# A change to a kernel

A Trainium2 kernel in Tile. Each change is traced through the code before it is run; then its result is given, and at the end why.

## The inputs

From the reference program:

~~~python
D_MODEL = 1024
BATCH = 1
SEQ = 1024
DEPTH = 1
CHUNK = 64
Q_BLOCK = 128
N_HEADS_A = 8
NOPE_DIM = 64
ROPE_DIM = 32
V_DIM_A = 64
Q_LORA = 384
KV_LORA = 256
N_HEADS_B = 8
HEAD_DIM_B = 64
WIDTH_A = N_HEADS_A * V_DIM_A
WIDTH_B = N_HEADS_B * HEAD_DIM_B
ROPE_THETA = 10000.0
EPS = 1e-6
SPLITS = (Q_LORA, KV_LORA, ROPE_DIM, WIDTH_A, WIDTH_B, WIDTH_B, WIDTH_B,
          N_HEADS_B, WIDTH_B, D_MODEL, D_MODEL)
D_IN = sum(SPLITS)
kernel_name = "hybrid_mla_fox_gated_block"
_drawn_inputs = setup_inputs
def setup_inputs(seed: int = 0) -> dict:
    key = jax.random.key(seed)
    ks = jax.random.split(key, 24)
    f32 = jnp.float32
    nrm = lambda k, shape, s: jax.random.normal(k, shape, f32) * s
    gain = lambda k, n: 1.0 + 0.05 * jax.random.normal(k, (DEPTH, n), f32)
    x = jax.random.normal(ks[0], (BATCH, SEQ, D_MODEL), f32)
    c = jax.random.normal(ks[1], (BATCH, D_MODEL), f32)
    offset = jax.random.randint(ks[2], (BATCH, 1), 0, 4096, dtype=jnp.int32)
    positions = offset + jnp.arange(SEQ, dtype=jnp.int32)[None, :]
    return {
        "x": x,
        "c": c,
        "positions": positions,
        "w_ada": nrm(ks[3], (DEPTH, D_MODEL, 3 * D_MODEL), 0.5 * D_MODEL ** -0.5),
        "b_ada": nrm(ks[4], (DEPTH, 3 * D_MODEL), 0.02),
        "norm_w": gain(ks[5], D_MODEL),
        "w_in": nrm(ks[6], (DEPTH, D_MODEL, D_IN), D_MODEL ** -0.5),
        "b_f": jax.random.uniform(ks[7], (DEPTH, N_HEADS_B), f32, 1.0, 5.0),
        "q_lora_norm_w": gain(ks[8], Q_LORA),
        "kv_lora_norm_w": gain(ks[9], KV_LORA),
        "w_uq": nrm(ks[10], (DEPTH, Q_LORA, N_HEADS_A * (NOPE_DIM + ROPE_DIM)), Q_LORA ** -0.5),
        "w_ukv": nrm(ks[11], (DEPTH, KV_LORA, N_HEADS_A * (NOPE_DIM + V_DIM_A)), KV_LORA ** -0.5),
        "qn_nope_a": gain(ks[12], NOPE_DIM),
        "qn_rope_a": gain(ks[13], ROPE_DIM),
        "kn_nope_a": gain(ks[14], NOPE_DIM),
        "kn_rope_a": gain(ks[15], ROPE_DIM),
        "qn_b": gain(ks[16], HEAD_DIM_B),
        "kn_b": gain(ks[17], HEAD_DIM_B),
        "w_branch_a": nrm(ks[18], (DEPTH, WIDTH_A, D_MODEL), WIDTH_A ** -0.5),
        "w_branch_b": nrm(ks[19], (DEPTH, WIDTH_B, D_MODEL), WIDTH_B ** -0.5),
        "w_out": nrm(ks[20], (DEPTH, D_MODEL, D_MODEL), D_MODEL ** -0.5),
    }
def setup_inputs(seed=0):
    import zlib
    import numpy as np
    out = dict(_drawn_inputs(seed))
    spreads = {}
    factors = {'b_ada': 5.072,
     'norm_w': 4.421,
     'q_lora_norm_w': 8.0,
     'kv_lora_norm_w': 8.0,
     'w_uq': 3.202,
     'qn_nope_a': 8.0,
     'qn_rope_a': 8.0,
     'kn_nope_a': 8.0,
     'kn_rope_a': 8.0,
     'qn_b': 8.0,
     'kn_b': 8.0}
    for name, (base, spread) in spreads.items():
        noise = np.random.default_rng([zlib.crc32(name.encode()), seed]).standard_normal(out[name].shape)
        drawn = base * np.exp(spread * noise) if base else spread * noise
        out[name] = __import__('jax').numpy.asarray(drawn.astype(out[name].dtype))
    for name, factor in factors.items():
        out[name] = (out[name] * factor).astype(out[name].dtype)
    return out
~~~

## The kernel

This version passes the check below. Parts that the changes do not touch are left out, as marked.

~~~python
from collections import deque
from contextlib import ExitStack
import numpy as np
import concourse.bass as bass
import concourse.bacc as bacc
import concourse.tile as tile
from concourse import mybir
from concourse.bass_utils import run_bass_kernel_spmd
F32 = mybir.dt.float32
F32R = mybir.dt.float32r
BF16 = mybir.dt.bfloat16
I32 = mybir.dt.int32
# ... lines 13 to 16 left out
P = 128
S = 1024
D = 1024
KT = 8
ST = 8
H = 8
NL = 6
# ... lines 24 to 26 left out
def _two_pi_parts(bits=7, n=5):
    rest, out = 2.0 * np.pi, []
    for _ in range(n):
# ... lines 30 to 32 left out
        out.append(float(c))
        rest -= c
    return out
class Slots:
    def __init__(self, pool, prefix, count, width):
        self.prefix, self.width, self.n = prefix, width, 0
        self.free, self.held, self.pools = deque(), {}, {}
        self.add(pool, count)
    def add(self, pool, count):
        for _ in range(count):
            tag = f"{self.prefix}{len(self.pools)}"
            self.pools[tag] = pool
            self.free.append(tag)
    def get(self, shape, dtype, name):
        if not self.free:
            raise RuntimeError(f"no slot for {name}: {[str(t.tensor.name) if hasattr(t, "tensor") else tag for t, tag in self.held.values()]}")
        tag = self.free.popleft()
        n = int(np.prod(shape[1:]))
        self.n += 1
        t = self.pools[tag].tile([P, self.width], dtype, tag=tag, name=f"{name}_{tag}_{self.n}")[0:shape[0], 0:n]
        if len(shape) == 3:
            t = t.rearrange("p (a b) -> p a b", a=shape[1])
        elif len(shape) == 4:
            t = t.rearrange("p (a b c) -> p a b c", a=shape[1], b=shape[2])
        self.held[id(t)] = (t, tag)
        return t
    def put(self, *tiles):
        for t in tiles:
            self.free.append(self.held.pop(id(t))[1])
class Net:
# ... lines 63 to 67 left out
    def rsqrt(self, ssq, n, count, tag, between=iter(())):
        nc, pool = self.nc, self.sp
        v, y, a = (pool.tile([P, 32], F32, tag=f"rs_{q}", name=f"{q}_{tag}", bufs=2)[:, 0:n] for q in "vya")
        nc.vector.tensor_scalar(out=v, in0=ssq, scalar1=1.0 / count, scalar2=EPS, op0=ALU.mult, op1=ALU.add)
        nc.vector.tensor_scalar(out=y.bitcast(I32), in0=v.bitcast(I32), scalar1=-0.5, scalar2=float(0x5F3759DF),
                                op0=ALU.mult, op1=ALU.add)
        for _ in range(3):
            next(between, None)
            nc.vector.scalar_tensor_tensor(out=a, in0=y, scalar=-0.5, in1=y, op0=ALU.mult, op1=ALU.mult)
            next(between, None)
# ... lines 78 to 80 left out
    def load_w(self, src, shape, name):
        raw = self.U.get(shape, F32, f"raw_{name}")
        self.nc.sync.dma_start(raw, src)
        return raw
    def split(self, raw, name, scale=None, engine=None):
        nc = self.nc
        engine = engine or nc.vector
        shape = list(raw.shape)
        hi = self.U.get(shape, F32R, f"hi_{name}")
        lo = self.U.get(shape, F32R, f"lo_{name}")
        step = 1 if scale is not None else (shape[1] + 1) // 2
        for a in range(0, shape[1], step):
            ks = slice(a, min(a + step, shape[1]))
            if scale is None:
                nc.scalar.copy(hi[:, ks], raw[:, ks])
                engine.tensor_tensor(out=lo[:, ks], in0=raw[:, ks], in1=hi[:, ks].bitcast(F32), op=ALU.subtract)
            else:
                nc.scalar.activation(hi[:, a], raw[:, a], AF.Copy, scale=scale[:, a:a + 1])
                nc.vector.scalar_tensor_tensor(out=lo[:, a], in0=raw[:, a], scalar=scale[:, a:a + 1],
                                               in1=hi[:, a].bitcast(F32), op0=ALU.mult, op1=ALU.subtract)
        self.U.put(raw)
        return hi, lo
# ... lines 103 to 110 left out
    def transpose(self, out, in_):
        self.pe_time += 107.0
        self.nc.tensor.transpose(out=out, in_=in_, identity=self.ident)
# ... lines 114 to 116 left out
    def fill_to(self, t):
        while self.fill is not None and self.pe_time < t and self.pe_time >= self.fill_from:
            r = next(self.fill, None)
            if r is None:
                self.fill = None
            elif r:
                self.fill_from = self.pe_time + (r if len(self.fbanks) == 1 else 0.0)
    def consts(self):
        nc, t, U = self.nc, self.t, self.U
# ... lines 126 to 139 left out
        self.lq = v[:, 32:35]
# ... lines 141 to 145 left out
        self.bf_row = v[:, 41:49]
        self.b_gate = v[:, 49:57]
        self.b1 = cp.tile([P, KT], F32, name="b1")
# ... lines 149 to 158 left out
    def rope_tables(self):
# ... lines 160 to 192 left out
        for nm, w in (("q", wqs), ("k", wk)):
            tab = Hs.get([P, 2, 256], F32, f"tab{nm}")
            self.tabs.append(tab)
# ... lines 196 to 202 left out
            tabs.append((C, Sn))
        self.tab_q, self.tab_k = tabs
        Hs.put(w1, w2, self.misc_raw)
    def phase0(self):
        nc, t, U, Hs = self.nc, self.t, self.U, self.Hs
        hi, lo = self.hT_hi, self.hT_lo
        xT = self.xT
        xs, wada, cqw = {}, {}, []
# ... lines 211 to 218 left out
        def load_cq(gi):
            cqw.append(self.load_w(t["w_cq"][:, 2 * gi:2 * gi + 2], [P, 2, 424], f"cq{gi}"))
# ... lines 221 to 230 left out
        ssq = self.sp.tile([P, ST], F32, name="xssq")
        def square(st):
            junk = Hs.get([P, 512], F32, f"junk{st}")
            nc.scalar.activation(junk.bitcast(BF16), xs[st], AF.Square, accum_out=ssq[:, st:st + 1])
            Hs.put(junk)
        def scale(pair, between=iter(())):
            a, b = pair
            r = self.rsqrt(ssq[:, a:b + 1], 2, D, f"x{a}", between)
            nc.gpsimd.tensor_scalar(out=xs[a], in0=xs[a], scalar1=r[:, 0:1], scalar2=0.0, op0=ALU.mult, op1=ALU.add)
            nc.vector.tensor_scalar(out=xs[b], in0=xs[b], scalar1=r[:, 1:2], scalar2=None, op0=ALU.mult)
        def warm(n, src):
            for _ in range(n):
                self.transpose(self.warm_bank[:, 0:P], src[:, 0:P])
        pts = {}
        def turn(st, wide):
            if wide:
                pt = self.bank("s", f"xt{st}")
                halves = [pt[:, 0:512], pt[:, 512:1024]]
# ... lines 249 to 251 left out
            for k in range(KT):
# ... lines 253 to 255 left out
        def evac(st, engines):
            cols = slice(st * P, (st + 1) * P)
            for j, e in enumerate(engines):
                src = pts[st][j].rearrange("p (k c) -> p k c", k=4)
                (nc.scalar.copy if e == "a" else nc.vector.tensor_copy)(xT[:, 4 * j:4 * j + 4, cols], src)
# ... lines 261 to 270 left out
        def ada_v(kt):
            w = wada[kt]
            for i, rc in enumerate(shares(kt)[0]):
                x, acc = w[rc // 4][:, rc % 4], parts[kt][:, 0]
                if i == 0:
                    nc.vector.tensor_scalar(out=acc, in0=x, scalar1=col(rc), scalar2=None, op0=ALU.mult)
                else:
                    nc.vector.scalar_tensor_tensor(out=acc, in0=x, scalar=col(rc), in1=acc, op0=ALU.mult, op1=ALU.add)
                yield
        def ada_s(kt):
            w = wada[kt]
            ws = lambda rc: w[rc // 4][:, rc % 4]
            v, sc, pl, _ = shares(kt)
            if v:
                parts[kt] = Hs.get([P, 2, 256], F32, f"acc{kt}")
            for rc in sc:
                nc.scalar.activation(ws(rc), ws(rc), AF.Copy, scale=col(rc))
            for rc in pl:
                nc.gpsimd.tensor_scalar(out=ws(rc), in0=ws(rc), scalar1=col(rc), scalar2=0.0, op0=ALU.mult, op1=ALU.add)
            if len(sc) == 4:
                pair = w[0][:, 2:4]
                nc.gpsimd.tensor_tensor(out=pair, in0=pair, in1=w[1][:, 0:2], op=ALU.add)
            for rc in (sc[1:2] if len(sc) == 4 else sc[1:]) + pl:
                nc.gpsimd.tensor_tensor(out=ws(sc[0]), in0=ws(sc[0]), in1=ws(rc), op=ALU.add)
        def ada_sum(kt, pas=None, rcs=None):
            w = wada[kt]
            v, sc, _, pe = shares(kt)
            if pas is None:
                pa = self.bank("t", f"pada{kt}")
                pas = pa[:, 0:64], pa[:, 64:128]
            pe = pe if rcs is None else rcs
            end = not pe or pe[-1] == shares(kt)[3][-1]
            for j in range(2):
                cs = slice(j * P, (j + 1) * P)
                ops = [(w[rc // 4][:, rc % 4, cs], col(rc).broadcast_to([P, 64])) for rc in pe]
                if v and end:
                    ops.append((parts[kt][:, 0, cs], ones))
                if sc and end:
                    ops.append((w[sc[0] // 4][:, sc[0] % 4, cs], ones))
                for i, (a, b) in enumerate(ops):
                    self.mm(pas[j], a, b, i == 0 and (rcs is None or pe[0] == shares(kt)[3][0]), end and i == len(ops) - 1)
            if not end:
                return
            nc.vector.tensor_scalar(out=gs[:, kt, 0:1], in0=pas[0][:, 0:1], scalar1=self.b_shift[:, kt:kt + 1], scalar2=None,
                                    op0=ALU.add)
            nc.vector.scalar_tensor_tensor(out=gs[:, kt, 1:2], in0=pas[1][:, 0:1], scalar=self.b1[:, kt:kt + 1],
                                           in1=self.nw[:, kt:kt + 1], op0=ALU.add, op1=ALU.mult)
            wada.pop(kt)
            if v:
                Hs.put(parts.pop(kt))
            U.put(*w)
        def modulate(kt, sts=range(NL)):
            c = slice(sts[0] * P, (sts[-1] + 1) * P)
            nc.vector.tensor_scalar(out=xT[:, kt, c], in0=xT[:, kt, c], scalar1=gs[:, kt, 1:2], scalar2=gs[:, kt, 0:1],
                                    op0=ALU.mult, op1=ALU.add)
            nc.scalar.copy(hi[:, kt, c], xT[:, kt, c])
        def low(kt, sts=range(NL)):
            c = slice(sts[0] * P, (sts[-1] + 1) * P)
            nc.vector.tensor_tensor(out=lo[:, kt, c], in0=xT[:, kt, c], in1=hi[:, kt, c].bitcast(F32), op=ALU.subtract)
        def products(kt, sts=range(NL)):
            wh, wl = self.cqw[kt // 2]
            for a, b in ((hi, wh), (hi, wl), (lo, wh)):
                for st in sts:
                    self.mm(banks[st][:, 0:424], a[:, kt, st * P:(st + 1) * P], b[:, kt % 2],
                            kt == 0 and b is wh and a is hi, kt == KT - 1 and a is lo)
        def late(st, wide):
            turn(st, wide)
            m = U.get([P, KT, P], F32, f"xm{st}")
            for k in range(KT):
                nc.vector.tensor_scalar(out=m[:, k], in0=pts[st][k // 4][:, k % 4 * P:(k % 4 + 1) * P],
                                        scalar1=gs[:, k, 1:2], scalar2=gs[:, k, 0:1], op0=ALU.mult, op1=ALU.add)
            cols = slice(st * P, (st + 1) * P)
            nc.scalar.copy(hi[:, :, cols], m)
            nc.vector.tensor_tensor(out=lo[:, :, cols], in0=m, in1=hi[:, :, cols].bitcast(F32), op=ALU.subtract)
            U.put(m)
        self.cqw = []
        self.gs = gs = self.sp.tile([P, KT, 2], F32, name="gs")
        ones = self.ones.broadcast_to([P, 64])
        self.warm_bank = self.bank("f", "warm")
        early = range(4)
        run = lambda gen: [None for _ in gen]
        for st in early:
            square(st)
        warm(26, xs[0])
        scale((0, 1))
        turn(1, False)
        turn(0, True)
        evac(1, "aa")
        ada_s(0)
        v = ada_v(0)
        scale((2, 3), v)
        run(v)
        evac(0, "aa")
        pas = self.bank("o", "pada0_0")[:, 0:64], self.bank("f", "pada0_1")[:, 0:64]
        ada_sum(0, pas)
        turn(3, False)
        turn(2, True)
        evac(3, "dd")
        self.cqw.append(cqw[0])
        wh = U.get([P, 2, 424], F32R, "hi_cq0")
        wl = U.get([P, 2, 424], F32R, "lo_cq0")
        nc.scalar.copy(wh, cqw[0])
        square(4)
        evac(2, "aa")
        accs = [self.bank("s", f"cq_s{i}") for i in range(2)]
        modulate(0, early)
        nc.vector.tensor_tensor(out=wl, in0=cqw[0], in1=wh.bitcast(F32), op=ALU.subtract)
        U.put(cqw[0])
        self.cqw[0] = wh, wl
        low(0, early)
        square(5)
        ada_s(1)
        v = ada_v(1)
        next(v)
        scale((4, 5), v)
        run(v)
        banks = [accs[0][:, 0:512], accs[0][:, 512:1024], accs[1][:, 0:512], accs[1][:, 512:1024]]
        products(0, early)
        pas = self.bank("o", "pada1_0")[:, 0:64], self.bank("f", "pada1_1")[:, 0:64]
        ada_sum(1, pas)
        ada_s(2)
        modulate(1, early)
        low(1, early)
        turn(5, False)
# ... lines 395 to 408 stand in the diff
        load_cq(2)
        load(5)
        modulate(2)
# ... lines 412 to 418 stand in the diff
                ada_s(kt + 3)
            if kt + 1 < KT:
                modulate(kt + 1)
            if kt + 4 < KT:
                if kt % 2:
                    load_cq(kt // 2 + 2)
                load(kt + 4)
                if kt == 3:
                    self.kvw = [self.load_w(t["w_ckv"][:, 4 * i:4 * i + 4], [P, 4, 256], f"ckv{i}") for i in range(2)]
                    load_x(6, 7)
            if 5 <= kt + 3 < KT:
                run(ada_v(kt + 3))
            if kt + 1 < KT:
# ... lines 432 to 443 stand in the diff
            self.lssq[lat, g] = self.sp.tile([P, 4], F32, tag=f"{lat}ssq", bufs=2, name=f"{lat}ssq{g}")
            self.lraw[lat, g] = [self.U.get([P, per, n], F32, f"{lat}raw{g}{i}") for i in range(4 // per)]
        x = st % 4
        return self.lraw[lat, g][x // per][:, x % per:x % per + count]
    def lat_evac(self, src, n, st, count, lat):
        nc = self.nc
        raw = self.lat_raw(n, st, count, lat)
        ssq = self.lssq[lat, st // 4]
        nc.scalar.copy(raw, src.rearrange("p (s n) -> p s n", s=count))
        for i in range(count):
            nc.scalar.activation(src[:, i * n:(i + 1) * n], raw[:, i], AF.Square,
                                 accum_out=ssq[:, st % 4 + i:st % 4 + i + 1])
    def lat_scale(self, n, g, lat):
        nc = self.nc
        r = self.rsqrt(self.lssq[lat, g], 4, n, f"{lat}{g}")
        for i in range(4):
            raw = self.lat_raw(n, 4 * g + i, 1, lat)[:, 0]
            nc.gpsimd.tensor_scalar(out=raw, in0=raw, scalar1=r[:, i:i + 1], scalar2=0.0, op0=ALU.mult, op1=ALU.add)
    def lat_turn(self, n, g, lat):
        nc = self.nc
        hi, lo = self.lat[lat]
        for k in range(n // P):
            pt = self.bank("t", f"lt{lat}{g}{k}")
            for i in range(4):
                self.transpose(pt[:, i * P:(i + 1) * P], self.lat_raw(n, 4 * g + i, 1, lat)[:, 0, k * P:(k + 1) * P])
            sl = slice(g * 512, (g + 1) * 512)
            nc.scalar.copy(hi[k][:, sl], pt)
            nc.vector.tensor_tensor(out=lo[k][:, sl], in0=pt, in1=hi[k][:, sl].bitcast(F32), op=ALU.subtract)
            if k == n // P - 1:
                self.U.put(*self.lraw.pop((lat, g)))
            yield
    def latents(self):
        nc, t, U = self.nc, self.t, self.U
        hi, lo = self.hT_hi, self.hT_lo
        one = U.get([2 * H, S], F32, "fg_one")
        nc.gpsimd.memset(one, 1.0)
        nc.sync.dma_start(self.bq_d[:, 2:4], one)
        nc.sync.dma_start(self.bk_d[:, 0:2], one)
        U.put(one)
        self.lat = {}
        def places(q, n):
            self.lat[q] = tuple([U.get([P, S], F32R, f"{q}T{e}{k}") for k in range(n)] for e in "hl")
        self.lraw, self.lssq = {}, {}
        self.kr = self.sp.tile([P, ST, 32], F32, name="kr_raw")
        self.z = self.sp.tile([P, H, ST], F32, name="z")
        def cq(st, o):
            sl = slice(st * P, (st + 1) * P)
            for kt in range(KT):
                wh, wl = self.cqw[kt // 2]
                self.mm3(o[:, 0:424], hi[:, kt, sl], lo[:, kt, sl], wh[:, kt % 2], wl[:, kt % 2], kt == 0, kt == KT - 1)
        def ev(st, o):
            nc.scalar.copy(self.kr[:, st], o[:, 384:416])
            nc.vector.tensor_tensor(out=self.z[:, :, st], in0=o[:, 416:424], in1=self.bf_row, op=ALU.add)
            self.lat_evac(o[:, 0:384], 384, st, 1, "cq")
        accs = {}
        def ckv(st, tag="t"):
            if st % 2 == 0:
                accs[st] = self.bank(tag, f"ckv{st}")
            o = accs[st - st % 2][:, st % 2 * 256:st % 2 * 256 + 256]
            sl = slice(st * P, (st + 1) * P)
            for kt in range(KT):
                wh, wl = self.kvs[kt // 4]
                self.mm3(o, hi[:, kt, sl], lo[:, kt, sl], wh[:, kt % 4], wl[:, kt % 4], kt == 0, kt == KT - 1)
        def kev(st):
# ... lines 508 to 516 stand in the diff
        ev(2, self.cq_banks[2])
        ev(3, self.cq_banks[3])
        ckv(2)
        self.lat_scale(384, 0, "cq")
        self.late(7, True)
        ckv(3)
        ev(4, self.cq_banks[4])
        ev(5, self.cq_banks[5])
        places("cq", 3)
        turns = {(q, g): self.lat_turn(n, g, q) for q, n in (("cq", 384), ("ckv", 256)) for g in range(2)}
        kev(0)
        ckv(4, "o")
        next(turns["cq", 0])
        ckv(5)
        kev(2)
        next(turns["cq", 0])
        cq6 = self.bank("f", "cq6")
        cq(6, cq6)
        next(turns["cq", 0])
        cq7 = self.bank("s", "cq7")
        cq(7, cq7)
        kev(4)
        ev(6, cq6)
        for pair in self.cqw:
            U.put(*pair)
        self.fill = self.fillers()
        next(self.fill)
        uq = [self.load_w(t["w_uq"][:, :, i * 256:(i + 1) * 256], [P, 3, 256], f"uq{i}") for i in range(3)]
        places("ckv", 2)
        ev(7, cq7[:, 0:512])
        ckv(6, "o")
        self.lat_scale(256, 0, "ckv")
        next(turns["ckv", 0])
        ckv(7)
        next(turns["ckv", 0])
        self.lat_scale(384, 1, "cq")
        kev(6)
        for pair in self.kvs:
            U.put(*pair)
        next(self.fill)
        next(turns["cq", 1])
        self.uq = [self.split(w, f"uq{i}", scale=self.lq) for i, w in enumerate(uq)]
        next(turns["cq", 1])
        next(turns["cq", 1])
        self.lat_scale(256, 1, "ckv")
        self.rope_tables()
        self.fill_to(self.pe_time + 9000)
        next(turns["ckv", 1])
        next(turns["ckv", 1])
    def krope(self):
        nc, sp, Hs = self.nc, self.sp, self.Hs
        work = Hs.get([P, 2, 256], F32, "krw")
        a, b = (work[:, j].rearrange("p (s c) -> p s c", c=32) for j in range(2))
        nc.vector.tensor_tensor(out=a, in0=self.kr, in1=self.kr, op=ALU.mult)
        ssq = sp.tile([P, ST], F32, name="kr_ssq")
        nc.vector.reduce_sum(ssq, a, axis=AX.X)
        r = self.rsqrt(ssq, ST, 32, "kr")
        nc.vector.tensor_tensor(out=self.kr, in0=self.kr, in1=r.unsqueeze(2).broadcast_to([P, ST, 32]), op=ALU.mult)
        C, Sn = self.tab_k
        nc.vector.tensor_tensor(out=a, in0=self.kr, in1=C, op=ALU.mult)
        nc.vector.tensor_tensor(out=b[:, :, 0:16], in0=self.kr[:, :, 16:32], in1=Sn[:, :, 0:16], op=ALU.mult)
        nc.vector.tensor_tensor(out=b[:, :, 16:32], in0=self.kr[:, :, 0:16], in1=Sn[:, :, 16:32], op=ALU.mult)
        nc.vector.tensor_tensor(out=self.kr, in0=a, in1=b, op=ALU.add)
        Hs.put(work)
        Hs.put(self.tabs[1])
    def forget(self):
        nc, t, Hs = self.nc, self.t, self.Hs
        n = H * ST
        z = self.z.rearrange("p h s -> p (h s)")
        work = [Hs.get([P, 512], F32, f"fg{i}") for i in range(3)]
        az, e, u, d, l, m = (work[0][:, 64 * j:64 * j + 64] for j in range(6))
        nc.scalar.activation(az, z, AF.Abs)
        nc.scalar.activation(e, az, AF.Exp, scale=-1.0)
        nc.vector.tensor_scalar(out=u, in0=e, scalar1=1.0, scalar2=None, op0=ALU.add)
        nc.vector.tensor_scalar(out=d, in0=u, scalar1=-1.0, scalar2=None, op0=ALU.add)
        nc.scalar.activation(l, u, AF.Ln)
        yield
        nc.vector.tensor_scalar(out=m, in0=d, scalar1=0.0, scalar2=None, op0=ALU.is_equal)
        nc.vector.tensor_tensor(out=d, in0=d, in1=m, op=ALU.add)
        nc.vector.reciprocal(d, d)
        nc.vector.tensor_tensor(out=l, in0=l, in1=d, op=ALU.mult)
        nc.vector.tensor_tensor(out=l, in0=l, in1=m, op=ALU.add)
        nc.vector.tensor_tensor(out=l, in0=l, in1=e, op=ALU.mult)
        nc.vector.scalar_tensor_tensor(out=l, in0=z, scalar=0.0, in1=l, op0=ALU.min, op1=ALU.subtract)
        yield
        pt = self.bank("t", "fg_pt")
        self.transpose(pt[0:n, 0:P], l)
        lT, cs, cum, tri = (work[1][0:n, P * j:P * j + P] for j in range(4))
        ch, cl, nh, nl = (work[2][0:n, P * j:P * j + P].bitcast(F32R) for j in range(4))
        tri = tri[:, 0:n]
        nc.sync.dma_start(tri, t["tri"])
        nc.vector.tensor_copy(lT, pt[0:n, 0:P])
        nc.vector.tensor_tensor_scan(out=cs, data0=lT, data1=lT, initial=0.0, op0=ALU.add, op1=ALU.bypass)
        yield
        po = self.bank("t", "fg_po")
        self.mm(po[0:n, 0:1], tri, cs[:, P - 1:P], True, True)
        off = self.sp.tile([n, 1], F32, name="fg_off")
        nc.vector.tensor_copy(off, po[0:n, 0:1])
        nc.vector.tensor_scalar(out=cum, in0=cs, scalar1=off, scalar2=None, op0=ALU.add)
        nc.vector.tensor_copy(ch, cum)
        nc.vector.tensor_tensor(out=cl, in0=cum, in1=ch.bitcast(F32), op=ALU.subtract)
        nc.vector.tensor_scalar(out=nh, in0=ch.bitcast(F32), scalar1=-1.0, scalar2=None, op0=ALU.mult)
        nc.vector.tensor_scalar(out=nl, in0=cl.bitcast(F32), scalar1=-1.0, scalar2=None, op0=ALU.mult)
        yield
        bq, bk = self.bq_d, self.bk_d
        for r, src in ((0, ch), (1, cl)):
            nc.sync.dma_start(bq[:, r].rearrange("h (s c) -> h s c", c=P), src.bitcast(F32))
        for r, src in ((2, nh), (3, nl)):
            nc.sync.dma_start(bk[:, r].rearrange("h (s c) -> h s c", c=P), src.bitcast(F32))
        Hs.put(*work)
        yield
    def g2q(self, sp):
        nc, U = self.nc, self.U
        cqh, cql = self.lat["cq"]
        ssq = self.sp.tile([P, 48], F32, tag="qssq", bufs=1, name=f"qssq{sp}")
        s2 = self.sp.tile([P, 32], F32, tag="qss2", bufs=1, name=f"qss2{sp}")
        raws = []
        for e in range(2):
# ... lines 635 to 637 left out
            for i in range(3):
                for k in range(3):
                    self.mm3(q[:, i * 256:(i + 1) * 256], cqh[k][:, sl], cql[k][:, sl],
                             self.uq[i][0][:, k], self.uq[i][1][:, k], k == 0, k == 2)
            raw = U.get([P, 768], F32, f"qraw{st}")
            raws.append(raw)
            nc.scalar.copy(raw, q[:, 0:768])
            nc.scalar.activation(q[:, 0:768], raw, AF.Square)
            nc.vector.reduce_sum(ssq[:, 24 * e:24 * e + 24], q[:, 0:768].rearrange("p (h d) -> p h d", d=32), axis=AX.X)
            if e == 0:
                self.fill_to(self.pe_time + 3000)
        s3 = ssq.rearrange("p (e h) -> p e h", e=2)
# ... lines 650 to 656 left out
        for e in range(2):
            st, raw, r = 2 * sp + e, raws[e], r2[:, 16 * e:16 * e + 16]
            qa = raw.rearrange("p (h d) -> p h d", d=96)
# ... lines 660 to 673 left out
            items.append((self.qa_d[st], qa, (U, raw)))
        self.store(*items)
    def store(self, *items):
        for dst, src, slot in self.pending:
            self.nc.sync.dma_start(dst, src)
            slot[0].put(slot[1])
        self.pending = items
    def g2k(self, sp):
        nc, U = self.nc, self.U
        ckh, ckl = self.lat["ckv"]
        ssq = self.sp.tile([P, 16], F32, tag="kssq", bufs=1, name=f"kssq{sp}")
        raws, items = [], []
        for e in range(2):
# ... lines 687 to 693 left out
            raw = self.Hs.get([P, H, 64], F32, f"kraw{st}")
            raws.append(raw)
            nc.scalar.copy(raw, kv[:, 0:512].rearrange("p (h d) -> p h d", d=64))
            v3 = kv[:, 512:1024].rearrange("p (h d) -> p h d", d=64)
            vhl = U.get([P, H, P], F32R, f"vhl{st}")
            nc.scalar.copy(vhl[:, :, 0:64], v3)
            nc.vector.tensor_tensor(out=vhl[:, :, 64:128], in0=v3, in1=vhl[:, :, 0:64].bitcast(F32), op=ALU.subtract)
            sq = kv[:, 0:512].rearrange("p (h d) -> p h d", d=64)
            nc.scalar.activation(sq, raw, AF.Square)
            nc.vector.reduce_sum(ssq[:, 8 * e:8 * e + 8], sq, axis=AX.X)
            items.append((self.va_d[st], vhl.bitcast(F32), (U, vhl)))
            if e == 0:
                self.fill_to(self.pe_time + 2500)
        r2 = self.rsqrt(ssq, 16, 64, f"g2k_{sp}")
        for e in range(2):
            st, raw, r = 2 * sp + e, raws[e], r2[:, 8 * e:8 * e + 8]
            ka = U.get([P, H, 96], F32, f"ka{st}")
            nc.vector.tensor_tensor(out=ka[:, :, 0:64], in0=raw, in1=r.unsqueeze(2).broadcast_to([P, H, 64]), op=ALU.mult)
            nc.gpsimd.tensor_scalar(out=ka[:, :, 64:96], in0=self.kr[:, st].unsqueeze(1).broadcast_to([P, H, 32]),
                                    scalar1=1.0, scalar2=0.0, op0=ALU.mult, op1=ALU.add)
            self.Hs.put(raw)
            items.append((self.ka_d[st], ka, (U, ka)))
        self.store(*items)
    def g1b(self, hook):
        nc, t, U, Hs = self.nc, self.t, self.U, self.Hs
# ... lines 719 to 723 left out
        yield False
        w[0] = [self.split(x, f"b0_{e}") for e, x in enumerate(w[0])]
        yield False
        self.rows = []
        for ci in range(6):
            kind, half = ci // 2, ci % 2
            for sp in range(4):
                if sp == 0:
                    load(ci + 1)
                if sp in (1, 2) and ci < 5:
                    w[ci + 1][sp - 1] = self.split(w[ci + 1][sp - 1], f"b{ci + 1}_{sp - 1}")
                u = 4 * ci + sp - 9
                for x in self.rows:
                    next(x, None)
                if 0 <= u < 15 and u % 2 == 0:
                    self.rows.append(self.gate_row(u // 2))
                    next(self.rows[-1])
# ... lines 741 to 743 left out
                for i in range(2):
                    st = 2 * sp + i
                    sl = slice(st * P, (st + 1) * P)
                    for kt in range(KT):
                        wh, wl = w[ci][kt // 4]
                        for e, (a, b) in enumerate(((self.hT_hi, wh), (self.hT_hi, wl), (self.hT_lo, wh))):
                            self.mm(acc[:, i * 256:(i + 1) * 256], a[:, kt, sl], b[:, kt % 4],
                                    kt == 0 and e == 0, kt == KT - 1 and e == 2)
                            if e == 2 and kt % 2 and (i, kt) != (1, KT - 1):
                                yield False
                a3 = acc.rearrange("p (g d) -> p g d", d=64)
                if kind == 2:
                    vhl = U.get([P, 8, P], F32R, f"bv{ci}_{sp}")
                    nc.scalar.copy(vhl[:, :, 0:64], a3)
# ... lines 758 to 760 left out
                else:
                    o = Hs.get([P, 8, 64], F32, f"bo{ci}_{sp}")
                    sq = Hs.get([P, 8, 64], F32, f"bsq{ci}_{sp}")
                    nc.scalar.copy(o, a3)
                    nc.scalar.activation(sq, o, AF.Square)
                    if sp == 0:
                        ssq = self.sp.tile([P, 32], F32, tag="bssq", bufs=2, name=f"bssq{ci}")
                        outs = []
                    nc.vector.reduce_sum(ssq[:, 8 * sp:8 * sp + 8], sq, axis=AX.X)
                    Hs.put(sq)
                    self.store_b()
                    outs.append(o)
                    if sp == 3:
                        r = self.rsqrt(ssq, 32, 64, f"b{ci}_{sp}")
                        dst = (self.qb_d, self.kb_d)[kind]
                        items = []
                        for j, o in enumerate(outs):
                            nc.vector.tensor_tensor(out=o, in0=o, op=ALU.mult,
                                                    in1=r[:, 8 * j:8 * j + 8].unsqueeze(2).broadcast_to([P, 8, 64]))
                            items.append((dst[2 * j:2 * j + 2, :, half * 256:half * 256 + 256].rearrange("s p c -> p s c"),
# ... lines 781 to 788 left out
                yield 1000.0
    def store_b(self, *items):
        for dst, src, slot in self.pending_b:
            self.nc.sync.dma_start(dst, src)
            slot[0].put(slot[1])
        self.pending_b = items
    def gate_row(self, ch):
# ... lines 796 to 798 left out
        yield
        yield
        for rc in range(8):
            nc.scalar.activation(w[:, rc], w[:, rc], AF.Copy, scale=self.c_col[:, rc:rc + 1])
            if rc:
                nc.gpsimd.tensor_tensor(out=w[:, 0], in0=w[:, 0], in1=w[:, rc], op=ALU.add)
        yield
        yield
# ... lines 807 to 814 left out
        yield
# ... lines 816 to 819 left out
        yield
# ... lines 821 to 825 left out
    def fillers(self):
        nc, t, U, Hs = self.nc, self.t, self.U, self.Hs
# ... lines 828 to 830 left out
        def load(k):
            if k < len(chunks):
                kind, c = chunks[k]
                src = t["w_t"][c] if kind == "t" else t["w_br"][kind, c]
                w[k] = self.load_w(src, [P, KT, P], f"f{k}")
# ... lines 836 to 845 left out
        def first():
            if 0 in w:
                w[0] = self.split(w[0], "f0")
# ... lines 849 to 851 left out
        yield from self.g1b(first)
        for pos, (k, u) in enumerate(todo):
            kind, c, e, sh = u
            for x in self.rows:
                next(x, None)
            start = pos == 0 or todo[pos - 1][0] != k
            last = pos + 1 == len(todo) or todo[pos + 1][0] != k
            if kind == 0 and start and c == 0:
                while len(self.y) < 4:
                    yield 1000.0
# ... lines 862 to 865 left out
            if (last if kind == "t" else (e, sh) == (0, 1)) and k + 1 < len(chunks):
                w[k + 1] = self.split(w[k + 1], f"f{k + 1}")
# ... lines 868 to 870 left out
            if kind == "t":
                ops = [(a[:, kt], b[:, kt, sl]) for kt in range(KT)
# ... lines 873 to 878 left out
            for i, (a, b) in enumerate(ops):
                self.mm(acc, a, b, i == 0, i == len(ops) - 1)
                if i < len(ops) - 1:
                    yield False
            if kind == "t":
                th = Hs.get([P, 512], F32, f"th{k}{sh}")
                nc.scalar.activation(th, acc, AF.Tanh, scale=0.5)
# ... lines 886 to 893 left out
            else:
# ... lines 895 to 899 left out
                else:
# ... lines 901 to 903 left out
                    nc.scalar.copy(self.hT_hi[:, c, sl], mf)
                    low.append((c, sh))
# ... lines 906 to 923 left out
            yield 1300. if kind == "t" and c < 8 else 1000.
    def w_out_load(self, c):
        self.wo[c] = [self.load_w(self.t["w_out"][c, k], [P, 2, 512], f"wo{c}{k}") for k in range(4)]
    def w_out_split(self, c, k):
        self.wo[c][k] = self.split(self.wo[c][k], f"wo{c}{k}", engine=self.nc.gpsimd)
    def load_y(self, br, k):
        self.y[4 * br + k] = self.load_w((self.ya_d if br == 0 else self.yb_d)[k], [P, S], f"y{br}{k}")
    def split_y(self, br, k):
        self.y[4 * br + k] = self.split(self.y[4 * br + k], f"y{br}{k}")
    def prep_a(self, n):
        nc, U = self.nc, self.U
# ... lines 935 to 937 left out
        for nm, dram, vec in spec:
            src = U.get([P, ST, P], F32, f"{nm}s{n}")
            nc.sync.dma_start(src[:, :, 0:96], dram[:, :, h].rearrange("s p d -> p s d"))
            srcs.append(src)
        yield
        ops = []
        for (nm, dram, vec), src in zip(spec, srcs):
            hi, lo = U.get([P, S], F32R, f"{nm}1_{n}"), U.get([P, S], F32R, f"{nm}2_{n}")
            ops += [hi, lo]
            for g in range(2):
                pt = self.bank("t", f"{nm}t{n}{g}")
                for i in range(4):
                    self.transpose(pt[0:96, i * P:(i + 1) * P], src[:, g * 4 + i, 0:96])
                x = (slice(0, 96), slice(g * 512, (g + 1) * 512))
                nc.scalar.activation(hi[x], pt[0:96], AF.Copy, scale=vec[0:96])
                nc.vector.scalar_tensor_tensor(out=lo[x], in0=pt[0:96], scalar=vec[0:96], in1=hi[x].bitcast(F32),
                                               op0=ALU.mult, op1=ALU.subtract)
                if g == 1:
                    U.put(src)
# ... lines 957 to 960 left out
                yield
    def prep_b(self, n):
        nc, U = self.nc, self.U
# ... lines 964 to 966 left out
        def load(nm, dram):
            src = U.get([P, ST, P], F32, f"{nm}s{n}")
            nc.sync.dma_start(src, dram[:, :, cols].rearrange("s p d -> p s d"))
            return src
# ... lines 971 to 975 left out
        def group(nm, src, vec, g):
            pt = self.bank("t", f"{nm}t{n}{g}")
            for i in range(4):
                self.transpose(pt[:, i * P:(i + 1) * P], src[:, g * 4 + i])
            sl = slice(g * 512, (g + 1) * 512)
            own = (slice(0, 64), slice(64, 128))
            for e in range(2):
                nc.scalar.activation(x1[nm, e][own[e], sl], pt[own[e]], AF.Copy, scale=vec[own[e]])
            for e in range(2):
                hi = x1[nm, e][own[e], sl].bitcast(F32)
                lo, again = (x2[nm, e][0:64, sl], x1[nm, e][own[1 - e], sl])[::1 if nm == "q" else -1]
                nc.vector.scalar_tensor_tensor(out=lo, in0=pt[own[e]], scalar=vec[own[e]], in1=hi,
                                               op0=ALU.mult, op1=ALU.subtract)
                nc.gpsimd.tensor_scalar(out=again, in0=hi, scalar1=1.0, scalar2=0.0, op0=ALU.mult, op1=ALU.add)
            if g == 1:
                U.put(src)
        src = load("q", self.qb_d)
        yield
        operands("q", self.bq_d)
        group("q", src, self.vqb, 0)
        yield
        group("q", src, self.vqb, 1)
        yield
        src = load("k", self.kb_d)
        yield
        operands("k", self.bk_d)
        group("k", src, self.vkb, 0)
# ... lines 1003 to 1006 left out
        yield
        group("k", src, self.vkb, 1)
        yield
# ... lines 1010 to 1013 left out
    def scores(self, n, i):
# ... lines 1015 to 1023 left out
        for pi, (qq, kk) in enumerate(passes):
# ... lines 1025 to 1038 left out
        def finish():
            sm = pa.tile([P, 1], F32, tag="sm", bufs=4, name=f"sm{n}_{i}")
            nc.scalar.activation(p[:, 0:w], sv, AF.Exp, bias=nm, accum_out=sm)
            yield
# ... lines 1043 to 1045 left out
            yield
        return finish()
    def turn(self, n, g, j):
# ... lines 1049 to 1051 left out
        pt = self.bank("t", f"pt{n}_{g}{j}")
        for i in range(i0, 4):
            self.transpose(pt[:, i * P:(i + 1) * P], self.p[n, 4 * g + i][:, j * P:(j + 1) * P])
# ... lines 1055 to 1058 left out
        nc.scalar.copy(ph[:, c0:], pt[:, c0:])
        nc.vector.tensor_tensor(out=pl[:, c0:], in0=pt[:, c0:], in1=ph[:, c0:].bitcast(F32), op=ALU.subtract)
        def product():
# ... lines 1062 to 1075 left out
            nc.scalar.copy(tmp[0:64], o[64:128])
# ... lines 1077 to 1083 left out
            if n % 2 == 1:
# ... lines 1085 to 1093 left out
                else:
                    nc.vector.tensor_tensor(out=op, in0=op, in1=gate[:, sl], op=ALU.mult)
                    self.y[7] = hi, lo = self.U.get([P, S], F32R, "yhi7"), self.U.get([P, S], F32R, "ylo7")
                    for e in range(2):
                        sl = slice(512 * e, 512 * e + 512)
                        op = self.opair[:, sl]
                        nc.scalar.copy(hi[:, sl], op)
# ... lines 1101 to 1103 left out
    def attention(self):
# ... lines 1105 to 1114 left out
        next(preps[0])
        self.fill_to(self.pe_time + 6000)
        next(preps[1])
        self.load_v(0)
        self.fill_to(self.pe_time + 1000)
        for _ in range(4):
            self.fill_to(self.pe_time + 1500)
            next(preps[0])
        for c, i in enumerate((0, 4, 1, 5, 2, 3, 6)):
            if c == 3:
                self.load_v(1)
            if c == 4:
                while not self.g1b_done:
                    next(self.fill)
                self.fbanks = "fg"
            if finish:
                next(finish)
            f = self.scores(0, i)
            if finish:
                next(finish)
            finish = f
            if c < 4:
                next(preps[1])
# ... lines 1138 to 1140 left out
        for n in range(N):
            for k in range(12):
# ... lines 1143 to 1145 left out
                if (n, k) in parts:
                    next(preps[parts[n, k]])
                last, finish = finish, None
                if last:
                    next(last)
                if k in ahead and n + ahead[k][0] < N:
                    finish = self.scores(n + ahead[k][0], ahead[k][1])
                if last:
                    next(last)
# ... lines 1155 to 1164 left out
                queue.append(pr)
        queue.pop(0)()
    def output(self):
        nc, t, Hs, U = self.nc, self.t, self.Hs, self.U
# ... lines 1169 to 1177 left out
        for u in range(2 * ST):
# ... lines 1179 to 1185 left out
            for k in range(KT):
                wh, wl = self.wo[c][k // 2]
                self.mm3(acc, self.hT_hi[:, k, sl], self.hT_lo[:, k, sl], wh[:, k % 2], wl[:, k % 2], k == 0, k == KT - 1)
# ... lines 1189 to 1193 left out
    def build(self):
# ... lines 1195 to 1212 left out
        self.hT_hi = hp.tile([P, KT, S], F32R, name="hT_hi")
        self.hT_lo = hp.tile([P, KT, S], F32R, name="hT_lo")
        self.U = Slots(hp, "u", 23, 1024)
        self.Hs = Slots(hp, "h", 11, 512)
        self.fill = None
# ... lines 1218 to 1227 left out
        with tc.manual_schedule():
            with tc.tile_pool(name="ps2a", bufs=1, space=PSUM) as self.ps2:
                self.consts()
                with tc.tile_pool(name="xp", bufs=1) as xp:
                    self.xT = xp.tile([P, KT, NL * P], F32, name="xT")
# ... lines 1233 to 1236 left out
                next(fg)
                self.krope()
                next(fg)
                for sp in range(4):
                    self.g2q(sp)
                    if sp < 3:
                        self.fill_to(self.pe_time + 8000)
                        next(fg)
                for hi, lo in self.uq + list(zip(*self.lat["cq"])):
# ... lines 1246 to 1250 left out
                self.uk = [self.split(w, f"ukv{i}", scale=self.lkv) for i, w in enumerate(uk)]
                self.fill_to(self.pe_time + 6000)
                next(fg, None)
# ... lines 1254 to 1257 left out
                for hi, lo in self.uk + list(zip(*self.lat["ckv"])):
# ... lines 1259 to 1263 left out
            for _ in self.fill or ():
# ... lines 1265 to 1333 left out
~~~

## The check

Each version is built for the chip and then run in the instruction-level simulator with its race detector on. The run must end, and the outputs must be finite and agree with the reference within bounds. A version can fail by a data race, a semaphore race, a deadlock, NaN or inf, wrong values, a read of memory that it has not written, or a refusal by the build. The simulator fills memory that was never written with NaN and refuses most reads of bytes that still belong to an earlier tile. Tile gives a tile its slot at its first write; tiles of one tag take their slots in the order in which the code first writes them, while other ready work may be reordered; a deadlock over slots is found when the kernel is built. The race detector takes semaphore waits and drains, with what follows from them, as order. Queue order serves between TensorE's matmuls and transposes, except in the row-tile case below; on another engine it does not order a compute instruction's write after an earlier compute instruction's read, whatever the distance. It also counts as data races, when nothing orders them, two engines on one PSUM bank and 32-partition quadrant, reads included; two matmuls from different row tiles of one tiling mode into one bank and quadrant; and two Pool instructions in which different Q7 cores both read or both write the same 16 partitions, the cores being counted from each operand's start partition. A wait on an engine's compute instruction covers its earlier compute instructions. Most reads of SBUF or PSUM bytes last written under another tensor's name are refused, padding included.

## Change 1, to the kernel above

~~~diff
--- before.py
+++ after.py
@@ -395,14 +395,15 @@
         run(ada_v(2))
         products(1, early)
         evac(5, "aa")
+        self.cqw.append(self.split(cqw[1], "cq1"))
         ada_sum(2)
         turn(4, False)
-        self.cqw.append(self.split(cqw[1], "cq1"))
         ada_s(3)
         evac(4, "aa")
         banks += [self.bank("o", "cq_o"), self.bank("f", "cq_f")]
         for kt in range(2):
             modulate(kt, (4, 5))
+        for kt in range(2):
             low(kt, (4, 5))
             products(kt, (4, 5))
         load(4)
@@ -412,7 +413,6 @@
         run(ada_v(3))
         ada_s(4)
         low(2)
-        ada_sum(3)
         run(ada_v(4))
         for kt in range(2, KT):
             if 5 <= kt + 3 < KT:
@@ -432,12 +432,21 @@
                 low(kt + 1)
             if kt % 2 == 0 and kt + 2 < KT:
                 self.cqw.append(self.split(cqw[kt // 2 + 1], f"cq{kt // 2 + 1}"))
-            products(kt)
+            if kt == 5:
+                square(6)
+                square(7)
+            if kt == 6:
+                scale((6, 7))
+                self.kvs = [self.split(w, f"ckv{i}") for i, w in enumerate(self.kvw)]
+            if kt == 2:
+                products(kt, range(4))
+                ada_sum(3)
+                products(kt, (4, 5))
+            else:
+                products(kt)
             if kt + 2 < KT:
                 ada_sum(kt + 2)
-        self.kvs = [self.split(w, f"ckv{i}") for i, w in enumerate(self.kvw)]
-        self.cq_banks = banks
-        self.late, self.square, self.scale = late, square, scale
+        self.cq_banks, self.late = banks, late
     def lat_raw(self, n, st, count, lat):
         g, per = st // 4, 1024 // n
         if (lat, g) not in self.lssq:
@@ -508,9 +517,6 @@
             self.lat_evac(accs[st][:, 0:512], 256, st, 2, "ckv")
         ev(0, self.cq_banks[0])
         ev(1, self.cq_banks[1])
-        self.square(6)
-        self.square(7)
-        self.scale((6, 7))
         ckv(0)
         ckv(1)
         self.late(6, True)
~~~

### Trace

1. Hunks in order.
 - Hunk 1: `self.cqw.append(self.split(cqw[1], "cq1"))` moves ahead of `ada_sum(2)` and `turn(4, False)`. This touches three U slots: raw, hi and lo. The loop over `kt in range(2)` splits in two, so both `modulate(kt, (4, 5))` calls precede both `low`/`products` pairs. This touches xT, hi and lo columns 512 to 767, and six accumulators.
 - Hunk 2: `ada_sum(3)` before the main loop is removed.
 - Hunk 3: squares 6 and 7 go to kt 5, `scale((6, 7))` and the ckv splits to kt 6, and `ada_sum(3)` goes to kt 2, between `products(kt, range(4))` and `products(kt, (4, 5))`. The names `self.square`, `self.scale` disappear.
 - Hunk 4: the three calls in `latents` are removed.

2. Does the earlier split of cq1 run out of U slots? `split` takes two slots before it puts raw. `ada_sum(2)` ends with `U.put(*w)`, which frees two; over this stretch as a whole the peak grows by two at most. The visible holdings there are wada[2] and wada[3] (4), the cq0 pair (2), raw cq1 (1), x tile 4 (about 1, its slot lines being left out), and the new pair (2). That makes about 10 of 23. Other loads stand in left-out lines, yet the margin is 13. No `no slot` error follows from the printed lines.

3. Split loop with kt 0 and 1. `modulate(0, (4,5))` writes xT[:,0,512:768] in place and copies it to hi; `modulate(1, ...)` does so for plane 1. `low(0)` then reads plane 0 of xT and hi, both written, and `products(0, (4,5))` reads hi and lo plane 0 and `self.cqw[0]`. At kt 1, `self.cqw[1 // 2]` is again entry 0. Group starts: `kt == 0 and b is wh and a is hi` gives a start only to the first product of each bank, "cq_o" and "cq_f", acquired just above. The planes are disjoint, so the new order changes no value. gs[:,0] and gs[:,1] come from `ada_sum(0)` and `ada_sum(1)`, both earlier.

4. Which gs columns exist when the main loop begins? The writer of gs[:, kt, 0:1] and gs[:, kt, 1:2] is the pair of VectorE instructions at the end of `ada_sum(kt)`. Before the loop the new code calls `ada_sum(0, pas)`, `ada_sum(1, pas)` and `ada_sum(2)`. `modulate(2)` in front of the loop reads gs[:,2], which `ada_sum(2)` wrote. Column 3 has no writer yet, since the removed line was `-        ada_sum(3)`.

5. First trip, kt = 2, in program order:
 - `if 5 <= kt + 3 < KT: ada_s(kt + 3)` gives ada_s(5).
 - `if kt + 1 < KT: modulate(kt + 1)` gives modulate(3).
 - `modulate(3)` issues `tensor_scalar(out=xT[:, 3, c], in0=xT[:, 3, c], scalar1=gs[:, 3, 1:2], scalar2=gs[:, 3, 0:1], ...)`.
 - Then come the loads, `run(ada_v(5))`, `low(3)`, and the cq2 split.
 - Only then `products(2, range(4))`, and after it the moved `ada_sum(3)`, which writes gs[:,3].

 The reader stands before its writer.

6. Might anything else have filled gs[:, 3, :]? The tile is `self.sp.tile([P, KT, 2], F32, name="gs")`, made in this function with no memset. Its other printed writers are the `ada_sum` calls, each on its own column, and `late` only reads it. Lines 395 to 408 appear in the diff and hold no write of column 3. Could scheduling place `ada_sum(3)` first? Dependencies are traced in code order: the later write becomes a write after a read, so it is held behind `modulate(3)` and cannot supply it. The block also runs under `tc.manual_schedule()`. The read therefore meets eight unwritten bytes per partition on every schedule.

7. What follows in later trips? In the simulator those bytes are NaN where nothing was ever written; if the read were let through, xT[:,3,0:768], hi plane 3 and lo plane 3 would become NaN. `products(3)` would carry that into all six cq accumulators. For kt = 3 and above the order is sound: `ada_sum(kt + 2)` at the end of trip kt gives gs[:, kt+2], and `modulate(kt + 1)` in the next trip asks for the same column. Trip 2 ends with ada_sum(4), and trip 3 asks for gs[:,4]. Only column 3 is missed.

8. The moved `ada_sum(3)` in itself: with `pas` None it takes `self.bank("t", ...)`, while the accumulators sit in "s", "o" and "f". Its starts clear bits in its own bank only. Splitting `products(2)` by st leaves each bank's sequence intact. wada[3] is held longer, two slots. Around trip 2 the sum is wada 3 to 6 (8), cq0 and cq1 pairs (4), and cq2 raw plus pair (3), 15 of 23, so a build error does not pre-empt the read.

9. Squares and scale. x tiles 6 and 7 are loaded at kt 3 by `load_x(6, 7)`. `square(6)` at kt 5 writes ssq[:,6:7] and takes one Hs junk at a time, with the share for kt 7 possibly held. `scale((6, 7))` at kt 6 reads ssq[:, 6:8], written, and scales in place before `late(6)`. The `rs_` tags have two buffers, and no other rsqrt lies between the call and the use of r.

10. ckv splits at kt 6: `self.kvw` was set at kt 3. The holdings are four cq pairs (8), two raws, x 6 and 7 (2), plus four new, 16 of 23. wada is empty after ada_sum(7) at kt 5. `self.kvs` is written before `ckv(0)` in `latents`. The removed attributes had their three printed uses removed with them.

11. Weighing. One fault is certain on every schedule: `modulate(3)` in trip 2 reads gs[:,3,0:2] before anything has written it. NaN would be its consequence, so the unwritten read is met first, with class E as the nearest alternative label. Nothing printed points to a race, deadlock or build refusal ahead of it. The forecast is a failure by a read of never-written memory.

Verdict before the run: it reads memory that it has not written, or goes out of bounds (chance of passing: 3 in 100).

### Result

The version read memory that it had not written, or went out of bounds.

~~~text
RuntimeError: Attempt to read data for sbuf tensor gs_142 (id: 36) accessed memory that's uninitialized
~~~

## Trying a fix

Steps 4 to 6 found it: `gs_142` is the tile `gs`, and `modulate(3)` in trip 2 reads column 3 before the moved `ada_sum(3)`. The repair must put that reader behind it; deferring `modulate(3)` and `low(3)` keeps the sum between the products.

~~~diff
--- before.py
+++ after.py
@@ -418,5 +418,5 @@
             if 5 <= kt + 3 < KT:
                 ada_s(kt + 3)
-            if kt + 1 < KT:
+            if 2 < kt < KT - 1:
                 modulate(kt + 1)
             if kt + 4 < KT:
@@ -429,5 +429,5 @@
             if 5 <= kt + 3 < KT:
                 run(ada_v(kt + 3))
-            if kt + 1 < KT:
+            if 2 < kt < KT - 1:
                 low(kt + 1)
             if kt % 2 == 0 and kt + 2 < KT:
@@ -442,4 +442,6 @@
                 products(kt, range(4))
                 ada_sum(3)
+                modulate(3)
+                low(3)
                 products(kt, (4, 5))
             else:
~~~

Column 3 of `gs` is written before `modulate(3)`, and planes 3 of `hi` and `lo` are complete before `products(3)` in trip 3. Trips 3 to 6 keep their calls. The edits take no slot or bank, so the traced count of 15 of 23 stands. The remaining risk is a fault hidden by the first, in the moved squares, scale or splits, or a use of a removed attribute in a left-out line; both look small. Chance of passing: 90 in 100.

The patched version passed the check.

The run confirms that the order is complete in the simulator; the patched version was not run on a chip. The patch cures the fault and keeps `ada_sum(3)` between the two parts of `products(2)`. It gives up issuing `modulate(3)` and `low(3)` ahead of `products(2, range(4))`. Calling `ada_sum(3)` before `modulate(3)` at the head of trip 2 would also mend it, but loses that placement. No hunk was tested alone.

## Why change 1 failed

The deciding rule is in the code: the instruction that writes a column must stand before the one that reads it, since Tile traces dependencies in code order. The check's rule against reading unwritten memory reports the breach. Before the change, `ada_sum(3)` ahead of the loop protected these lines.

A chip would be harmed too (not run): `modulate(3)` would scale and shift plane 3 of `xT` with leftover SBUF contents, and `products(3)` would add that to the latents.

The trace in hindsight. The forecast was right. Step 5 decided it; steps 4 and 6 hold too.

Step 1 is false in "six accumulators": the split loop's `products(kt, (4, 5))` touches two, `banks[4]` and `banks[5]`.

Step 10 is false in "16 of 23": `split` puts the first raw before the second pair is taken. On its own items, 8 + 2 + 2 + 2 - 1 + 2 gives a peak of 15.

Step 2's "two at most" rests on left-out lines of `turn` and of the x loads; steps 9 and 10 also lean on left-out load lines.

That the failing version was built and ran disposes of slot exhaustion in it. The patched version's pass shows that the rest of the change, as a whole, hid no second fault that the check reports.

To carry over. When a producer call is moved into a software-pipelined loop whose body consumes index kt + 1, write out the first trip in program order and check that each index consumed there already has its writer.
